# A change to a kernel

A Trainium2 kernel in raw Bass for eight cores. Each change is traced through the code before it is run; then its result is given, and at the end why.

## The inputs

From the reference program:

~~~python
D_MODEL = 2048
BATCH = 4
SEQ = 2048
DEPTH = 1
DEC_BATCH = 32
DEC_SEQ = 4
PAST_LEN = 8192
HEAD_DIM = 128
H_A = 8
H_B = 4
C_B = 128
H_M = 4
W_A = H_A * HEAD_DIM
W_B = H_B * C_B
W_M = H_M * HEAD_DIM
MIX_WIDTH = W_A + W_B + W_M
D_FF = 5632
DILATED = ((128, 1), (512, 4), (2048, 16))
WIN_MAX = 2048
BLK = 128
CHUNK = 128
N_MEM = 256
N_BUCKETS = 32
REL_MAX_DIST = WIN_MAX
EPS = 1e-6
SCALE = HEAD_DIM ** -0.5
IN_SPLITS = (W_A, 2 * W_A, 3 * W_A, 3 * W_A + W_B, 3 * W_A + 2 * W_B)
IN_WIDTH = 3 * W_A + 2 * W_B + W_M
def setup_inputs(seed: int = 0) -> dict:
    key = jax.random.key(seed)
    keys = iter(jax.random.split(key, 40))
    def nrm(shape, scale=1.0):
        return scale * jax.random.normal(next(keys), shape, jnp.float32)
    def gain(shape):
        return 1.0 + 0.05 * nrm(shape)
    w_buf = min(WIN_MAX, PAST_LEN)
    return {
        'x_prompt': nrm((BATCH, SEQ, D_MODEL)),
        'x_sample': nrm((DEC_BATCH, DEC_SEQ, D_MODEL)),
        'cache_win_k': nrm((DEPTH, DEC_BATCH, w_buf, H_A, HEAD_DIM)),
        'cache_win_v': nrm((DEPTH, DEC_BATCH, w_buf, H_A, HEAD_DIM)),
        'cache_mem_k': nrm((DEPTH, DEC_BATCH, N_MEM, H_M, HEAD_DIM)),
        'cache_mem_v': nrm((DEPTH, DEC_BATCH, N_MEM, H_M, HEAD_DIM)),
        'mem_prompt': nrm((BATCH, N_MEM, D_MODEL)),
        'rel_bias': nrm((N_BUCKETS, H_A), 0.5),
        'g_ffn1': gain((DEPTH, D_MODEL)),
        'w1_gate': nrm((DEPTH, D_MODEL, D_FF), D_MODEL ** -0.5),
        'w1_up': nrm((DEPTH, D_MODEL, D_FF), D_MODEL ** -0.5),
        'w1_down': nrm((DEPTH, D_FF, D_MODEL), D_FF ** -0.5),
        'g_mix': gain((DEPTH, D_MODEL)),
        'w_in': nrm((DEPTH, D_MODEL, IN_WIDTH), D_MODEL ** -0.5),
        'g_qa': gain((DEPTH, HEAD_DIM)),
        'g_ka': gain((DEPTH, HEAD_DIM)),
        'g_sgu': gain((DEPTH, H_B, C_B)),
        'w_sgu': nrm((DEPTH, H_B, CHUNK, CHUNK), CHUNK ** -0.5),
        'b_sgu': 1.0 + 0.1 * nrm((DEPTH, H_B, CHUNK)),
        'g_qm': gain((DEPTH, HEAD_DIM)),
        'g_mem': gain((DEPTH, D_MODEL)),
        'w_mem_kv': nrm((DEPTH, D_MODEL, 2 * W_M), D_MODEL ** -0.5),
        'g_km': gain((DEPTH, HEAD_DIM)),
        'g_mix_out': gain((DEPTH, MIX_WIDTH)),
        'w_out': nrm((DEPTH, MIX_WIDTH, D_MODEL), MIX_WIDTH ** -0.5),
        'g_ffn2': gain((DEPTH, D_MODEL)),
        'w2_gate': nrm((DEPTH, D_MODEL, D_FF), D_MODEL ** -0.5),
        'w2_up': nrm((DEPTH, D_MODEL, D_FF), D_MODEL ** -0.5),
        'w2_down': nrm((DEPTH, D_FF, D_MODEL), D_FF ** -0.5),
    }
~~~

## The kernel

This version passes the check below. Parts that the changes do not touch are left out, as marked.

~~~python
import contextlib
import numpy as np
import concourse.bass as bass
import concourse.mybir as mybir
from concourse.bass_utils import run_bass_kernel_spmd
F32 = mybir.dt.float32
BF16 = mybir.dt.bfloat16
AF = mybir.ActivationFunctionType
ALU = mybir.AluOpType
AX = mybir.AxisListType
NCORES = 8
D = 2048
NCH = 16
DFF = 5632
NF = 44
TP = 1024
TS = 16
# ... lines 18 to 24 left out
T2 = [(0, 512), (512, 512)]
# ... lines 26 to 63 left out
        self.full = {}
        self.freed = {}
# ... lines 66 to 69 left out
        before = self.holder[b]
        self.count[by] = self.count.get(by, 0) + 1
        self.bank[label] = b
        self.freed[label] = self.count[by]
# ... lines 74 to 91 left out
class Kernel:
# ... lines 93 to 96 left out
        self.banks = Banks()
# ... lines 98 to 100 left out
    def declare(self):
        def din(name, shape):
            return self.nc.dram_tensor(name, list(shape), F32, kind="ExternalInput").ap()
        def dout(name, shape):
            return self.nc.dram_tensor(name, list(shape), F32, kind="ExternalOutput").ap()
        def dscr(name, shape, dt):
            return self.nc.dram_tensor(name, list(shape), dt).ap()
        self.xpT, self.xmT, self.memT = din("xpT", [NCH, 128, T]), din("xmT", [NCH, 128, TP]), din("memT", [NCH, 128, 256])
        self.w1gu, self.w1d = din("w1gu", [NF, 128, 4096]), din("w1d", [8, 128, NF, 256])
        self.w2gu, self.w2d = din("w2gu", [NF, 128, 4096]), din("w2d", [8, 128, NF, 256])
        self.win, self.wout, self.wmem = din("win", [18, 128, 4096]), din("wout", [8, 128, 4096]), din("wmem", [4, 128, 4096])
        self.pbias = din("pbias", [8, 128, NPB])
# ... lines 113 to 119 stand in the diff
        self.kvp_k, self.kvp_v = dscr("kvp_k", [8, 128, TP], BF16), dscr("kvp_v", [8, TP, 128], BF16)
        self.kvl_v = dscr("kvl_v", [8, TP, 128], BF16)
        self.mkv = dscr("mkv", [128, 2048], BF16)
        self.hscr = dscr("hscr", [NCH, 128, T], F32)
    def layout(self):
# ... lines 125 to 129 left out
        al = at(0)
# ... lines 131 to 134 left out
        self.RST = [al([T], F32) for _ in range(2)]
        self.rsc = al([10], F32)
        self.sq = [al([512], BF16) for _ in range(3)]
        self.sg = [al([512], F32) for _ in range(3)]
        self.rstd = self.sg
# ... lines 140 to 146 stand in the diff
        self.RA = al([NCH, T], BF16)
        b_off = al.off
# ... lines 149 to 153 left out
        for p, off in (("P0", b_off), ("P1", a_off), ("P2", a_off)):
            al = at(off)
            self.ACTB[p] = al([8, T], BF16)
            self.WD[p] = [al([8, 256], BF16) for _ in range(2)]
            spare[p] = al.off
        self.XN = {"P0": self.RA, "P1": self.RB, "P2": self.RB}
        self.CAT = self.RA
        al = at(spare["P0"])
        self.memN = al([NCH, 256], BF16)
        assert al.off <= r_off
        al = at(free_off)
        self.memX = [al([2, 256], F32) for _ in range(2)]
        self.zm = al([2, 256], F32)
        self.rsm = al([2], F32)
        self.mkb = [al([512], BF16) for _ in range(2)]
        self.mvf = al([2, 512], F32)
        self.mvb = al([2, 512], BF16)
        al = at(free_off)
        self.KS = al([8, TS], F32)
        self.vsa = al([1024], F32)
# ... lines 174 to 180 stand in the diff
        self.qsh = al([12, TS, 2], BF16)
        self.lgn = al([3, 128], F32)
# ... lines 183 to 186 left out
        al = at(spare["P1"])
# ... lines 188 to 191 left out
        assert al.off <= b_off
        al = at(r_off)
        self.KT = al([8, 2 * TP], BF16)
        self.V1 = [al([9, 128], BF16) for _ in range(2)]
        self.V4 = [al([3, 4, 128], BF16) for _ in range(2)]
        self.V16 = [al([16, 128], BF16) for _ in range(2)]
        pb_off = al.off
        self.PB = [al([NPB], F32) for _ in range(2)]
        self.WT = al([4, 128], BF16)
        self.bsgu = al([512], F32)
        assert al.off <= free_off
        al = at(r_off)
        self.zsv = al([8, 256], F32)
        self.vtok = [al([8, 256], BF16) for _ in range(2)]
        self.zsq = al([256], F32)
        self.ssv = al([16], F32)
        assert al.off <= r_off + 5 * TP
        al = at(pb_off)
        self.mkT = al([4, 256], BF16)
        self.mvtok = al([2, 512], BF16)
# ... lines 212 to 219 stand in the diff
        self.Pt = [al([512], BF16) for _ in range(4)]
        self.rden = [al([512], F32) for _ in range(2)]
        assert al.off <= z_off
        al = at(z_off)
        self.Z = [al([512], F32) for _ in range(6)]
        al = at(z_off)
        self.u = [al([TP], F32) for _ in range(2)]
        self.obf = [al([512], F32) for _ in range(2)]
        al = at(z_off)
        self.hb = [al([T], F32) for _ in range(2)]
    def semaphores(self):
# ... lines 231 to 233 left out
        self.psum_full = sem("psum_full")
        self.freed_by = {n: sem("freed_" + n) for n in ("act", "dve", "st", "sma", "smd")}
        self.act_freed, self.dve_freed, self.st_freed = self.freed_by["act"], self.freed_by["dve"], self.freed_by["st"]
        self.sma_freed, self.smd_freed = self.freed_by["sma"], self.freed_by["smd"]
        self.wr_in = [sem("wr_in%d" % i) for i in range(4)]
# ... lines 239 to 247 left out
        self.nb_out, self.vb_out = [sem("nb_out%d" % i) for i in range(2)], [sem("vb_out%d" % i) for i in range(2)]
# ... lines 249 to 257 left out
        self.vbf_set = sem("vbf_set")
        self.vf_out, self.vbf_out = [sem("vf_out%d" % i) for i in range(2)], [sem("vbf_out%d" % i) for i in range(2)]
# ... lines 260 to 269 left out
    def build(self):
        self.tables()
        with self.nc.Block() as block:
            @block.tensor
            def _(e):
                self.pe(e)
            @block.scalar
            def _(e):
                self.act(e)
            @block.vector
            def _(e):
                self.dve(e)
            @block.gpsimd
            def _(e):
                self.pool(e)
            @block.sync
            def _(e):
# ... lines 287 to 333 left out
        self.slab_of = {}
        self.slab_end = {}
# ... lines 336 to 434 left out
        bank, before = self.banks.take(label, by, b)
# ... lines 436 to 440 left out
        self.banks.full[label] = self.banks.n
    def bank_of(self, label):
        return self.PS[self.banks.bank[label]]
# ... lines 444 to 467 left out
        for ti in range(len(tiles)):
            self.group(e, (name, ti), "st", banks[ti])
    def norm_add_pe(self, e, name, tiles, c, ti):
        n = tiles[ti][1]
        m = self.square_pe(e, (name, c, ti), self.bank_of((name, ti)), n, 2048, c == 0, c == NCH - 1)
        if c == NCH - 1:
            self.complete(m, (name, ti))
            self.rst_no[name, ti] = self.n_rst
            self.n_rst += 1
# ... lines 477 to 487 left out
    def xn_act(self, e, name, c, t0, n, ti):
        which, _, xn = self.norm_of(name)
# ... lines 490 to 492 left out
    def rst_act(self, e, name, ti, t0, n):
        _, rst, _ = self.norm_of(name)
# ... lines 495 to 497 left out
        e.wait_ge(self.st_freed, self.banks.freed[name, ti])
# ... lines 499 to 504 left out
    def ffn_pe(self, e, p, tiles, norm, nxt, stat_banks):
        XN, ACTB, WD = self.XN[p], self.ACTB[p], self.WD[p]
        nt = len(tiles)
# ... lines 508 to 511 left out
        for gi, (g0, gn) in enumerate(FGROUPS):
            for f, ti in self.units(p, gi, tiles):
# ... lines 514 to 518 left out
                if ti == 0:
                    e.wait_ge(self.wr_in[q % 4], 16 * (q // 4 + 1))
                for k in range(2):
                    label = (p, "gu"[k], f, ti)
                    ps = self.group(e, label, "dve")
                    for ko in range(NCH):
                        if f == 0 and k == 0:
                            if p == "P0":
                                e.wait_ge(self.xnd_set, ti * NCH + ko + 1)
                            else:
                                e.wait_ge(self.xn_set, self.xn_no[norm, ko, ti])
# ... lines 530 to 545 left out
            for ds in range(8):
                d = self.wd_of[p, g0, ds]
                e.wait_ge(self.wd_in[d % 2], 16 * (d // 2 + 1))
                for j in range(2):
                    for ti, (t0, n) in enumerate(tiles):
                        if ds == 0 and j == 0:
                            e.wait_ge(self.dve_freed, self.banks.freed[p, "u", g0 + gn - 1, ti])
# ... lines 553 to 563 left out
    def ffn_act(self, e, p, tiles, nxt):
        nt = len(tiles)
        pl = 0
        for gi, (g0, gn) in enumerate(FGROUPS):
            for f, ti in self.units(p, gi, tiles):
# ... lines 569 to 577 left out
                e.wait_ge(self.dve_freed, self.banks.freed[p, "g", f, ti])
# ... lines 579 to 582 left out
            for ds in range(8):
                if gi == LAST and nxt is not None:
                    for m in (ds * 2, ds * 2 + 1):
                        for ti, (t0, n) in enumerate(tiles):
                            e.wait_ge(self.dve_freed, self.banks.freed[p, "d", g0, m, ti])
# ... lines 588 to 593 left out
    def ffn_dve(self, e, p, tiles, norm, which):
        nt = len(tiles)
        _, rst, _ = self.norm_of(norm)
        pl = 0
        for gi, (g0, gn) in enumerate(FGROUPS):
            for f, ti in self.units(p, gi, tiles):
# ... lines 600 to 612 left out
                e.tensor_tensor(out=sg[:, :n], in0=self.bank_of(gate)[:, :n], in1=rst[:, t0:t0 + n], op=ALU.mult).then_inc(self.dve_freed, 1)
# ... lines 614 to 617 left out
                e.tensor_tensor(out=self.ACTB[p][:, f - g0, t0:t0 + n], in0=sg[:, :n], in1=self.bank_of(up)[:, :n],
                                op=ALU.mult).then_inc(self.dve_freed, 1)
# ... lines 620 to 622 left out
            for ds in range(8):
                for m in (ds * 2, ds * 2 + 1):
                    for ti, (t0, n) in enumerate(tiles):
                        d = (p, "d", g0, m, ti)
                        e.wait_ge(self.psum_full, self.banks.full[d])
                        e.scalar_tensor_tensor(out=self.R[:, m, t0:t0 + n], in0=self.bank_of(d)[:, :n], scalar=0.5,
                                               in1=self.R[:, m, t0:t0 + n], op0=ALU.mult, op1=ALU.add).then_inc(self.dve_freed, 1)
                self.steps_dve(e, p, pl)
                pl += 1
    def slabs_pool(self, e, last):
        while self.n_loaded <= min(last, len(self.slab_src) - 1):
            q = self.n_loaded
            if q >= 4:
                e.wait_ge(self.psum_full, self.slab_end[q - 4])
            e.dma_start(out=self.WR[q % 4].rearrange("p a b -> p (a b)"), in_=self.slab_src[q]).then_inc(self.wr_in[q % 4], 16)
            self.n_loaded += 1
    def wd_pool(self, e, p, wd, g0, gn, ds):
        d = self.wd_of[p, g0, ds]
# ... lines 641 to 647 stand in the diff
        e.dma_start(out=self.WD[p][d % 2][:, :gn, :], in_=wd[ds, :, g0:g0 + gn, :]).then_inc(self.wd_in[d % 2], 16)
    def ffn_pool(self, e, p, wd):
        pl = 0
        for g0, gn in FGROUPS:
            for f in range(g0, g0 + gn):
                self.slabs_pool(e, self.slab_of[p, f])
# ... lines 654 to 658 left out
            self.slabs_pool(e, self.slab_of[p, g0 + gn - 1] + 3)
            self.tiles_pool(e, p, pl)
            self.slabs_pool(e, self.slab_of[p, g0 + gn - 1] + 4)
# ... lines 662 to 666 left out
        for ti, (t0, n) in enumerate(T3):
# ... lines 668 to 682 left out
    def steps_pe(self, e, p, pl):
        for name, i in self.steps[p].get(pl, ()):
# ... lines 685 to 697 left out
            elif name == "mk":
                q = self.slab_of["mk", i]
                ps = self.group(e, ("mk", i), "smd", 7)
                e.wait_ge(self.wr_in[q % 4], 16 * (q // 4 + 1))
# ... lines 702 to 711 left out
            elif name == "mv":
                q = self.slab_of["mv", i]
                ps = self.group(e, ("mv", i), "smd", 7)
                e.wait_ge(self.wr_in[q % 4], 16 * (q // 4 + 1))
# ... lines 716 to 723 left out
    def steps_act(self, e, p, pl):
        for name, i in self.steps[p].get(pl, ()):
# ... lines 726 to 732 left out
            elif name == "mrs":
# ... lines 734 to 736 left out
                e.wait_ge(self.sma_freed, self.banks.freed["nM"])
                e.activation(out=r, in_=r, func=AF.Exp, scale=-0.5).then_inc(self.rstm_set, 1)
            elif name == "mksq":
                e.wait_ge(self.smd_freed, self.banks.freed["mk", i])
                self.square_act(e, ("mk", i), self.zm.rearrange("p a b -> p (a b)"), 512)
            elif name == "mkrs":
# ... lines 743 to 747 left out
                e.wait_ge(self.sma_freed, self.banks.freed["mkst", i])
# ... lines 749 to 751 left out
    def steps_dve(self, e, p, pl):
        for name, i in self.steps[p].get(pl, ()):
# ... lines 754 to 768 left out
            elif name == "mv":
                e.wait_ge(self.psum_full, self.banks.full["mv", i])
                e.wait_ge(self.smd_freed, self.banks.freed["rsm"])
# ... lines 772 to 775 left out
                if i == 1:
                    e.wait_ge(self.smd_freed, self.banks.freed["mv", 1])
# ... lines 778 to 780 left out
    def prev_pe(self, e):
        XN = self.RA
        for i in range(26):
            if i < 24:
# ... lines 785 to 787 left out
                if ti == 0 and h % 2 == 0:
                    e.wait_ge(self.wr_in[q % 4], 16 * (q // 4 + 1))
                ps = self.group(e, ("zk", i), "dve")
                for ko in range(NCH):
                    if h == 0:
                        e.wait_ge(self.xn_set, self.xn_no["n1P", ko, ti])
                    m = e.matmul(ps[:, :n], lhsT=self.WR[q % 4][:, ko, (h % 2) * 128:(h % 2) * 128 + 128], rhs=XN[:, ko, t0:t0 + n],
                                 start=(ko == 0), stop=(ko == NCH - 1))
                self.complete(m, ("zk", i))
                self.slab_end[q] = self.banks.n
# ... lines 798 to 805 left out
        ps = self.group(e, "rsp", "dve")
        e.wait_ge(self.rst_set, self.rst_no["n1P", 2] + 1)
        for b in range(9):
            nt = 128 if b < 8 else TS
            m = e.matmul(ps[:nt, b:b + 1], lhsT=self.RST[1][0:1, b * 128:b * 128 + nt], rhs=self.onef[0:1, 0:1], start=True, stop=True)
        self.complete(m, "rsp")
        self.norm_begin_pe(e, "n0", T2, [6, 7])
        for c in range(NCH):
# ... lines 814 to 832 stand in the diff
            if i < 24:
                n = T3[i % 3][1]
                e.wait_ge(self.dve_freed, self.banks.freed["zk", i])
# ... lines 836 to 838 left out
        for c in range(NCH):
            if c % 2 == 0:
                e.wait_ge(self.x_in[c // 2], 32)
            for ti, (t0, n) in enumerate(T2):
                self.xn_act(e, "n0", c, t0, n, ti)
        for ti, (t0, n) in enumerate(T2):
            self.rst_act(e, "n0", ti, t0, n)
    def rstd_act(self, e, label, n, used):
# ... lines 847 to 851 left out
        e.activation(out=r, in_=self.bank_of(label)[:, :n], func=AF.Ln, bias=self.epsc[:, 0:1], scale=1.0).then_inc(self.act_freed, 1)
        e.wait_ge(self.act_freed, self.banks.freed[label])
        e.activation(out=r, in_=r, func=AF.Exp, scale=-0.5).then_inc(self.rstd_set, 1)
    def prev_dve(self, e):
# ... lines 856 to 860 left out
        e.tensor_copy(out=self.XNS, in_=self.RA[:, :, TP:T]).then_inc(self.xns_set, 1)
        for i in range(27):
            if i < 24:
# ... lines 864 to 867 left out
                e.tensor_tensor(out=self.Zp[i % 6][:, :n], in0=self.bank_of(("zk", i))[:, :n], in1=rst[:, t0:t0 + n],
                                op=ALU.mult).then_inc(self.dve_freed, 1)
            if i >= 3:
# ... lines 871 to 880 left out
                else:
                    e.scalar_tensor_tensor(out=self.nb[h % 2][:, t0:TP], in0=z[:, :TP - t0], scalar=gka, in1=r[:, :TP - t0],
                                           op0=ALU.mult, op1=ALU.mult)
                    e.scalar_tensor_tensor(out=self.KS[:, h, :], in0=z[:, TP - t0:n], scalar=gka, in1=r[:, TP - t0:n],
                                           op0=ALU.mult, op1=ALU.mult).then_inc(self.kn_set, 1)
        e.wait_ge(self.psum_full, self.banks.full["rsp"])
# ... lines 887 to 903 stand in the diff
            e.wait_ge(self.sq_full, self.sq_no["n1P", 2 * j + 1, 2] + 1)
            e.dma_start(out=self.R[:, 2 * j:2 * j + 2, 0:TP], in_=self.xmT[2 * j:2 * j + 2].rearrange("c p t -> p c t")).then_inc(self.x_in[j], 16)
        for h in range(8):
            e.wait_ge(self.kn_set, 3 * h + 3)
# ... lines 908 to 919 stand in the diff
            i = self.n_tile
# ... lines 921 to 934 stand in the diff
        e.dma_start(out=self.o_cv, in_=self.zsr[:TS, :]).then_inc(self.smp_out, 16)
    def smp_pe(self, e, name, i):
        if name == "qp":
            q = self.slab_of["qp", i]
            W = self.WR[q % 4]
# ... lines 940 to 943 left out
            e.wait_ge(self.wr_in[q % 4], 16 * (q // 4 + 1))
            if i < 8:
                for j in range(2):
                    c = 2 * i + j
                    for ko in range(NCH):
                        m = e.matmul(self.bank_of("qc")[:, c * TS:(c + 1) * TS], lhsT=W[:, ko, j * 128:(j + 1) * 128], rhs=self.XNS[:, ko, :],
                                     start=(ko == 0), stop=(ko == NCH - 1))
            else:
                for ko in range(NCH):
                    m = e.matmul(self.bank_of("qr")[:TS, (i - 8) * 256:(i - 7) * 256], lhsT=self.XNS[:, ko, :], rhs=W[:, ko, :],
                                 start=(ko == 0), stop=(ko == NCH - 1))
# ... lines 955 to 1023 left out
    def smp_act(self, e, name, i):
        if name == "qsq":
            e.wait_ge(self.smd_freed, self.banks.freed["qc"])
# ... lines 1027 to 1031 left out
        elif name == "qrs":
# ... lines 1033 to 1035 left out
            e.wait_ge(self.sma_freed, self.banks.freed["qst"])
# ... lines 1037 to 1048 left out
    def smp_dve(self, e, name, i):
        zq, zsr, qsh = self.zq, self.zsr[:TS, :], self.qsh
        g3 = lambda a: a.rearrange("p (g c) -> p g c", g=4)
# ... lines 1052 to 1058 stand in the diff
            e.tensor_scalar(out=zsr, in0=self.bank_of("qr")[:TS, :], scalar1=self.rsc[:TS, 8:9], scalar2=None, op0=ALU.mult).then_inc(self.smd_freed, 1)
            e.wait_ge(self.smd_freed, self.banks.freed["qr"])
            s = e.tensor_tensor(out=self.zsr2[:TS, :], in0=zsr, in1=zsr, op=ALU.mult)
            self.smp_then(e, s)
            e.tensor_reduce(out=self.ssr[:TS, 0:4], in_=g3(self.zsr2[:TS, :]), axis=AX.X, op=ALU.add).then_inc(self.ssr_set, 1)
# ... lines 1064 to 1078 left out
        elif name == "newp":
# ... lines 1080 to 1085 left out
            e.wait_ge(self.smd_freed, self.banks.freed["new"])
            e.tensor_tensor(out=zq[:, 12:16, :], in0=self.den[:, 0:4, :], in1=zq[:, 12:16, :], op=ALU.mult)
        elif name == "newr":
            e.wait_ge(self.lgn_exp, 1)
            e.tensor_reduce(out=self.pn[:TS, :], in_=self.lgn[:TS, :, :].rearrange("p c x -> p x c"), axis=AX.X, op=ALU.add).then_inc(self.pn_set, 1)
        elif name == "lg":
# ... lines 1092 to 1095 left out
            e.tensor_reduce(out=self.lg.rearrange("p a b -> p (a b)"), in_=ps.rearrange("p (x l) -> p x l", l=2), axis=AX.X, op=ALU.add).then_inc(self.smd_freed, 1)
            e.wait_ge(self.smd_freed, self.banks.freed["lgt", i])
# ... lines 1098 to 1101 left out
        elif name == "fin":
            O, X = self.bank_of("O"), self.bank_of("DEN")
# ... lines 1104 to 1127 left out
    def item_slab(self, kind, h):
        return self.slab_of["X", {"QM": 16, "K": 4, "Q": 0}[kind] + h // 2]
    def mix_plan(self):
        plan, done = [], 0
        def att(n):
            nonlocal done
# ... lines 1134 to 1140 stand in the diff
        for i in range(40):
            plan.append(("z", i))
# ... lines 1143 to 1159 left out
        before = []
# ... lines 1161 to 1176 left out
        assert squares == 30
# ... lines 1178 to 1184 left out
    def mix_pe(self, e):
        XN = self.RB
        items = self.mix_items()
# ... lines 1188 to 1196 stand in the diff
                if kind == "w" and i == 0:
# ... lines 1198 to 1206 stand in the diff
                ps = self.group(e, "rsx", "dve")
                for b in range(8):
# ... lines 1209 to 1212 left out
            elif kind == "u":
                g, ti = i // 2, i % 2
                t0, n = T2[ti]
                q = self.slab_of["X", 12 + g // 2]
                if i % 4 == 0:
                    e.wait_ge(self.wr_in[q % 4], 16 * (q // 4 + 1))
                ps = self.group(e, ("U", g, ti), "dve")
                for ko in range(NCH):
                    m = e.matmul(ps, lhsT=self.WR[q % 4][:, ko, (g % 2) * 128:(g % 2) * 128 + 128], rhs=XN[:, ko, t0:t0 + n],
                                 start=(ko == 0), stop=(ko == NCH - 1))
                self.complete(m, ("U", g, ti))
                self.slab_end[q] = self.banks.n
# ... lines 1225 to 1233 left out
            elif kind == "z":
# ... lines 1235 to 1237 left out
                if ti == 0 and h % 2 == 0:
                    e.wait_ge(self.wr_in[q % 4], 16 * (q // 4 + 1))
# ... lines 1240 to 1259 left out
            elif kind == "mo":
                h = i // 2
                e.wait_ge(self.act_freed, self.banks.freed["ms", i, 1])
# ... lines 1263 to 1285 left out
    def mix_act(self, e):
        e.wait_ge(self.ks_out, 32)
        e.wait_ge(self.smp_out, 16)
        e.wait_ge(self.dve_freed, self.banks.freed["rsx"])
        self.rstd_base = 24
# ... lines 1291 to 1302 stand in the diff
                    e.wait_ge(self.vtok_set, 1)
                e.wait_ge(self.psum_full, self.banks.full["w", s, b])
                e.activation(out=self.zsv[:, b, :], in_=self.bank_of(("w", s, b))[:, 0:256], func=AF.Identity,
                             scale=self.rsc[:, b:b + 1]).then_inc(self.act_freed, 1)
# ... lines 1307 to 1311 left out
            elif kind == "z":
                e.wait_ge(self.dve_freed, self.banks.freed["z", i])
                self.square_act(e, ("sz", i), self.Z[i % 6], 512)
            elif kind == "st":
                self.rstd_act(e, ("sz", i), 512, self.zn_set)
            elif kind == "ms":
# ... lines 1318 to 1324 stand in the diff
                    e.wait_ge(self.psum_full, self.banks.full["ms", i, mt])
                    e.activation(out=self.Pt[(2 * i + mt) % 4], in_=self.bank_of(("ms", i, mt)), func=AF.Exp, scale=SCALE).then_inc(self.act_freed, 1)
            elif kind == "mo":
                r = self.rden[i % 2]
                if i >= 2:
                    e.wait_ge(self.dve_freed, self.banks.freed["mo", i - 2])
                e.wait_ge(self.psum_full, self.banks.full["md", i])
                e.activation(out=r, in_=self.bank_of(("md", i)), func=AF.Ln).then_inc(self.act_freed, 1)
                e.wait_ge(self.act_freed, self.banks.freed["md", i])
# ... lines 1334 to 1336 left out
            elif kind == "cq":
                c, ti = self.early_square(i)
                t0, n = T3[ti]
                if i == 0:
                    e.wait_ge(self.dve_freed, self.banks.freed["mo", 7])
# ... lines 1342 to 1345 left out
            elif kind == "cn":
# ... lines 1347 to 1354 left out
                e.wait_ge(self.sma_freed, self.banks.freed[label])
                e.activation(out=r, in_=r, func=AF.Exp, scale=-0.5).then_inc(self.rstd_set, 1)
    def mix_dve(self, e):
# ... lines 1358 to 1361 left out
        e.tensor_copy(out=self.CAT[:, :, TP:T], in_=self.CATS).then_inc(self.cats_set, 1)
        e.wait_ge(self.psum_full, self.banks.full["rsx"])
        e.tensor_copy(out=self.rsc[:, 0:8], in_=self.bank_of("rsx")[:, 0:8]).then_inc(self.dve_freed, 1)
# ... lines 1365 to 1375 stand in the diff
                                    in1=self.mc[:, M_TRIU:M_TRIU + 128].unsqueeze(1).to_broadcast([128, 4, 128]), op=ALU.mult).then_inc(self.wt_set, 1)
            elif kind == "w":
                e.wait_ge(self.act_freed, self.banks.freed["w", s, b])
# ... lines 1379 to 1384 left out
                e.tensor_reduce(out=self.ssv[:, 2 * b:2 * b + 2], in_=self.zsq.rearrange("p (g c) -> p g c", g=2), axis=AX.X, op=ALU.add).then_inc(self.zsq_set, 1)
# ... lines 1386 to 1389 left out
            elif kind == "u":
                g, ti = i // 2, i % 2
                t0, n = T2[ti]
# ... lines 1393 to 1399 left out
                e.tensor_tensor(out=self.u[g % 2][:, t0:t0 + n], in0=self.bank_of(("U", g, ti)), in1=rst[:, t0:t0 + n], op=ALU.mult).then_inc(self.dve_freed, 1)
            elif kind == "mix":
                for ti, (t0, n) in enumerate(T2):
# ... lines 1403 to 1406 left out
                    e.scalar_tensor_tensor(out=self.obf[ti].rearrange("p (j t) -> p j t", j=4), in0=self.bank_of(label).rearrange("p (j t) -> p j t", j=4),
                                           scalar=self.cst[:, C_GSGU + i:C_GSGU + i + 1],
                                           in1=self.bsgu[:, i * 128:(i + 1) * 128].unsqueeze(1).to_broadcast([128, 4, 128]),
                                           op0=ALU.mult, op1=ALU.add).then_inc(self.dve_freed, 1)
                    e.wait_ge(self.dve_freed, self.banks.freed[label])
                    e.tensor_tensor(out=self.CAT[:, 8 + i, t0:t0 + n], in0=self.obf[ti], in1=self.u[i % 2][:, t0:t0 + n], op=ALU.mult).then_inc(self.catb_set, 1)
            elif kind == "z":
# ... lines 1414 to 1418 left out
                e.tensor_tensor(out=self.Z[i % 6], in0=self.bank_of(("z", i)), in1=rst[:, T2[ti][0]:T2[ti][0] + 512], op=ALU.mult).then_inc(self.dve_freed, 1)
# ... lines 1420 to 1437 left out
            elif kind == "mo":
# ... lines 1439 to 1441 left out
                e.tensor_tensor(out=self.CAT[:, 12 + h, ti * 512:ti * 512 + 512], in0=self.bank_of(("mo", i)), in1=self.rden[i % 2], op=ALU.mult).then_inc(self.dve_freed, 1)
# ... lines 1443 to 1452 left out
            elif kind == "cg":
# ... lines 1454 to 1457 left out
                    x = e.tensor_scalar(out=self.CAT[:, c, t0:t0 + n], in0=self.CAT[:, c, t0:t0 + n], scalar1=self.cst[:, C_G + 32 + c:C_G + 33 + c],
                                        scalar2=None, op0=ALU.mult)
# ... lines 1460 to 1476 stand in the diff
                e.wait_ge(self.zn_set, i + 1)
                e.dma_start(out=self.o_wkT[h, :, ti * 512:ti * 512 + 512], in_=self.Z[i % 6]).then_inc(self.zn_out[i % 6], 16)
# ... lines 1479 to 1481 left out
            if kind == "K" and ti == 1 and h >= 2:
                self.head_sp(e, h)
# ... lines 1484 to 1490 stand in the diff
        e.dma_start(out=self.bsgu, in_=self.d_mc[:, M_BSGU:M_BSGU + 512]).then_inc(self.mc_in, 16)
        e.dma_start(out=self.mkT.rearrange("p a b -> p (a b)"), in_=self.mkv[:, 0:1024]).then_inc(self.mkv_in, 16)
        e.dma_start(out=self.mvtok.rearrange("p a b -> p (a b)"), in_=self.mkv[:, 1024:2048]).then_inc(self.mkv_in, 16)
        e.dma_start(out=self.KT[:, :, 0:TP], in_=self.kvp_k.rearrange("h d t -> d h t")).then_inc(self.kt_in, 16)
    def head_sp(self, e, h):
# ... lines 1496 to 1502 left out
        e.dma_start(out=self.V1[i][:, 0, :], in_=self.kvp_v[h, 896:1024, :]).then_inc(self.head_in[i], 16)
        e.dma_start(out=self.V1[i][:, 1:9, :], in_=self.kvl_v[h].rearrange("(t p) c -> p t c", p=128)).then_inc(self.head_in[i], 16)
        e.dma_start(out=self.V4[i][:, 0, :, :], in_=self.kvp_v[h, 512:1024, :].rearrange("(i r) c -> i r c", r=4)).then_inc(self.head_in[i], 16)
        for a in range(2):
            e.dma_start(out=self.V4[i][:, 1 + a, :, :], in_=self.kvl_v[h, a * 512:(a + 1) * 512, :].rearrange("(i r) c -> i r c", r=4)).then_inc(self.head_in[i], 16)
        e.dma_start(out=self.V16[i][0:64, :, :], in_=self.kvp_v[h].rearrange("(i r) c -> i r c", r=16)).then_inc(self.head_in[i], 16)
        e.dma_start(out=self.V16[i][64:128, :, :], in_=self.kvl_v[h].rearrange("(i r) c -> i r c", r=16)).then_inc(self.head_in[i], 16)
# ... lines 1510 to 1575 left out
    def attn_dve(self, e, t):
        if t == 0:
            e.wait_ge(self.act_freed, self.act_before)
            for half in range(2):
                e.memset(self.PS[4 + half][:, :], 0.0)
# ... lines 1581 to 1587 stand in the diff
                pb = self.PB[h % 2]
                if it == 0:
# ... lines 1590 to 1594 left out
                if it in (0, 1, 6, 7):
                    c = B_1A if it == 0 else B_1B
                    e.scalar_tensor_tensor(out=tm, in0=ps, scalar=SCALE, in1=pb[:, c:c + 512], op0=ALU.mult, op1=ALU.add).then_inc(self.dve_freed, 1)
                else:
                    r, c, n = (8, B_16, 64) if it in (4, 5) else (2, B_4A if it < 4 else B_4B, 256)
                    e.scalar_tensor_tensor(out=tm.rearrange("p (r c) -> p r c", r=r), in0=ps.rearrange("p (r c) -> p r c", r=r), scalar=SCALE,
                                           in1=pb[:, c:c + n].unsqueeze(1).to_broadcast([128, r, n]), op0=ALU.mult, op1=ALU.add).then_inc(self.dve_freed, 1)
# ... lines 1602 to 1611 left out
    def attn_act(self, e, t):
        if t < 84:
            if t < 80:
                e.wait_ge(self.dve_freed, self.banks.freed["s", t])
# ... lines 1616 to 1622 left out
    def half_act(self, e, h, half):
        if h == 0:
            e.wait_ge(self.dve_freed, self.banks.freed["mo", 7])
# ... lines 1626 to 1634 left out
        for c, ti in self.late_squares()[part]:
# ... lines 1636 to 1652 left out
        self.banks.use = [0, 1, 2, 3, 4]
        for ti in range(3):
            self.out_group(e, 0, ti, "ob", range(8, 16))
        self.late_pe(e, 1)
        for ti in range(3):
# ... lines 1658 to 1666 left out
    def out_group(self, e, m, ti, part, chunks):
        t0, n = T3[ti]
        q = self.slab_of["O", m // 2]
        if m % 2 == 0 and ti == 0 and part == "ob":
            e.wait_ge(self.wr_in[q % 4], 16 * (q // 4 + 1))
        if m == 0 and part == "ob":
            e.wait_ge(self.catn_set, 3 + ti + 1)
        ps = self.group(e, (part, m, ti), "dve")
        for ko in chunks:
# ... lines 1676 to 1678 left out
        self.slab_end[q] = self.banks.n
    def out_act(self, e):
# ... lines 1681 to 1683 left out
        for c, ti in early:
# ... lines 1685 to 1689 left out
        for c, ti in late:
# ... lines 1691 to 1694 left out
        for ti, (t0, n) in enumerate(T3):
            r = self.RST[0][:, t0:t0 + n]
            e.wait_ge(self.dve_freed, self.banks.freed["cl", ti])
# ... lines 1698 to 1704 left out
        for ti, (t0, n) in enumerate(T3):
            self.rst_act(e, "n2", ti, t0, n)
    def out_dve(self, e):
        for ti, (t0, n) in enumerate(T3):
# ... lines 1709 to 1714 left out
        for ti in range(3):
            self.out_b_dve(e, 0, ti)
        for ti, (t0, n) in enumerate(T3):
            e.wait_ge(self.psum_full, self.banks.full["cl", ti])
            e.tensor_tensor(out=self.RST[0][:, t0:t0 + n], in0=self.bank_of(("cl", ti))[:, :n], in1=self.RST[0][:, t0:t0 + n], op=ALU.add).then_inc(self.dve_freed, 1)
# ... lines 1720 to 1723 left out
        for ti in range(3):
# ... lines 1725 to 1729 left out
    def out_b_dve(self, e, m, ti):
# ... lines 1731 to 1734 left out
        e.tensor_tensor(out=self.R[:, m, t0:t0 + n], in0=self.bank_of(("ob", m, ti))[:, :n], in1=self.hb[m % 2][:, t0:t0 + n],
                        op=ALU.add).then_inc(self.dve_freed, 1)
    def out_a_dve(self, e, m, ti):
# ... lines 1738 to 1745 left out
        e.tensor_tensor(out=tm, in0=self.bank_of(("oa", m, ti))[:, :n], in1=self.RST[0][:, t0:t0 + n], op=ALU.mult).then_inc(self.dve_freed, 1)
        e.wait_ge(self.dve_freed, self.banks.freed["oa", m, ti])
        e.tensor_tensor(out=self.R[:, m, t0:t0 + n], in0=tm, in1=self.R[:, m, t0:t0 + n], op=ALU.add).then_inc(self.hr_set, 1)
    def out_sp(self, e):
# ... lines 1750 to 1753 left out
        for m in range(16):
            if m >= 2:
                e.wait_ge(self.dve_freed, self.banks.freed["ob", m - 2, 2])
            e.dma_start(out=self.hb[m % 2], in_=self.hscr[m]).then_inc(self.h_in[m % 2], 16)
    def store_sp(self, e):
        for m in range(16):
            e.wait_ge(self.dve_freed, self.banks.freed["P2", "d", FGROUPS[-1][0], m, 2])
# ... lines 1761 to 1841 left out
        for half in range(2):
# ... lines 1843 to 1852 left out
        b, half = c // 2, c % 2
# ... lines 1854 to 1883 left out
        b, half = c // 2, c % 2
# ... lines 1885 to 1903 left out
~~~

## The check

Each version is built for the chip and then run in the instruction-level simulator with its race detector on. The run must end, and the outputs must be finite and agree with the reference within bounds. A version can fail by a data race, a semaphore race, a deadlock, NaN or inf, wrong values, a read of memory that it has not written, or a refusal by the build. The simulator fills memory that was never written with NaN and refuses most reads of bytes that still belong to an earlier tile. The race detector takes semaphore waits and drains, with what follows from them, as order. Queue order serves between TensorE's matmuls and transposes, except in the row-tile case below; on another engine it does not order a compute instruction's write after an earlier compute instruction's read, whatever the distance. It also counts as data races, when nothing orders them, two engines on one PSUM bank and 32-partition quadrant, reads included; two matmuls from different row tiles of one tiling mode into one bank and quadrant; and two Pool instructions in which different Q7 cores both read or both write the same 16 partitions, the cores being counted from each operand's start partition. A wait on an engine's compute instruction covers its earlier compute instructions. Most reads of SBUF or PSUM bytes last written under another tensor's name are refused, padding included.

## Change 1, to the kernel above

~~~diff
--- before.py
+++ after.py
@@ -113,7 +113,7 @@
         self.ctile = din("ctile", [80, 128, 1024])
         self.d_cst, self.d_sc, self.d_mc = din("cst", [128, NCST]), din("sc", [128, NSC]), din("mc", [128, NMC])
         self.yT = dout("yT", [NCH, 128, T])
-        self.o_wkT, self.o_wv = dout("o_wkT", [8, 128, TP]), dout("o_wv", [4, 8, 128, 256])
+        self.o_wkT, self.o_wv = dout("o_wkT", [8, 128, TP]), dout("o_wv", [2, 8, 128, 512])
         self.o_wks, self.o_wvs = dout("o_wks", [128, 128]), dout("o_wvs", [TS, 1024])
         self.o_mkT, self.o_mv = dout("o_mkT", [2, 128, 512]), dout("o_mv", [2, 128, 512])
         self.o_cv = dout("o_cv", [TS, 512])
@@ -140,7 +140,8 @@
         self.XNS = al([NCH, TS], BF16)
         self.CATS = al([NCH, TS], BF16)
         wr_off = al.off
-        self.WR = [al([NCH, 256], BF16) for _ in range(4)]
+        self.WR2 = [al([2, NCH, 256], BF16) for _ in range(2)]
+        self.WR = [self.WR2[i // 2][:, i % 2] for i in range(4)]
         at_wr = at(wr_off)
         self.WP = [at_wr([32, 128], BF16) for _ in range(4)]
         a_off = al.off
@@ -174,7 +175,7 @@
         kv_off = al.off
         self.Zp = [al([348], F32) for _ in range(6)]
         self.nb = [al([TP], BF16) for _ in range(2)]
-        self.vb = [al([4, 256], BF16) for _ in range(2)]
+        self.vb = [al([2, 512], BF16) for _ in range(2)]
         al = at(kv_off)
         self.tile = [al([8, 128], BF16) for _ in range(6)]
         self.zq = al([16, TS], F32)
@@ -212,8 +213,8 @@
         al = at(pb_off + NPB)
         self.mc = al([NMC], F32)
         al = at(free_off)
-        self.vf = [al([4, 256], F32) for _ in range(2)]
-        self.vbf = [al([4, 256], BF16) for _ in range(2)]
+        self.vf = [al([2, 512], F32) for _ in range(2)]
+        self.vbf = [al([2, 512], BF16) for _ in range(2)]
         z_off = al.off
         al = at(free_off)
         self.tmp = [al([512], F32) for _ in range(2)]
@@ -641,7 +642,7 @@
         if d >= 2:
             e.wait_ge(self.psum_full, self.wd_end[d - 2])
         if g0 == 0 and ds < 2 and p == "P1":
-            e.wait_ge(self.psum_full, self.banks.full["vp", 3, 8])
+            e.wait_ge(self.psum_full, self.banks.full["vp", 1, 8])
             e.wait_ge(self.xns_set, 1)
         if g0 == 0 and ds < 2 and p == "P2":
             e.wait_ge(self.psum_full, self.banks.full["oa", 15, 2])
@@ -814,19 +815,22 @@
             for ti in range(2):
                 self.n_xn += 1
                 self.xn_no["n0", c, ti] = self.n_xn
-        for v in range(36):
+        for v in range(18):
             s, b = v // 9, v % 9
             nt = 128 if b < 8 else TS
-            q = self.slab_of["PK", 4 + s]
+            q = self.slab_of["PK", 4 + 2 * s]
+            assert q % 2 == 0
             if b == 0:
-                e.wait_ge(self.wr_in[q % 4], 16 * (q // 4 + 1))
+                for k in (q, q + 1):
+                    e.wait_ge(self.wr_in[k % 4], 16 * (k // 4 + 1))
             ps = self.group(e, ("vp", s, b), "dve")
             for ko in range(NCH):
-                m = e.matmul(ps[:nt, 0:256], lhsT=XN[:, ko, b * 128:b * 128 + nt], rhs=self.WR[q % 4][:, ko, :], start=(ko == 0), stop=(ko == NCH - 1))
+                m = e.matmul(ps[:nt, :], lhsT=XN[:, ko, b * 128:b * 128 + nt], rhs=self.WR2[q % 4 // 2][:, :, ko, :], start=(ko == 0), stop=(ko == NCH - 1))
             self.complete(m, ("vp", s, b))
-            self.slab_end[q] = self.banks.n
-            if v >= 4:
-                self.norm_add_pe(e, "n0", T2, (v - 4) // 2, (v - 4) % 2)
+            self.slab_end[q] = self.slab_end[q + 1] = self.banks.n
+            if v >= 2:
+                for ti in range(2):
+                    self.norm_add_pe(e, "n0", T2, v - 2, ti)
     def prev_act(self, e):
         self.rstd_base = 0
         for i in range(26):
@@ -887,17 +891,17 @@
         e.tensor_copy(out=self.rsc[:, 0:8], in_=self.bank_of("rsp")[:, 0:8])
         e.tensor_copy(out=self.rsc[:TS, 8:9], in_=self.bank_of("rsp")[:TS, 8:9]).then_inc(self.dve_freed, 1)
         e.wait_ge(self.dve_freed, self.banks.freed["rsp"])
-        for s in range(4):
+        for s in range(2):
             for b in range(9):
-                u = s * 2 + b // 4
-                if b in (0, 4) and u >= 2:
-                    e.wait_ge(self.vb_out[u % 2], 32 * (u // 2))
+                u = s * 4 + b // 2
+                if b in (0, 2, 4, 6) and u >= 2:
+                    e.wait_ge(self.vb_out[u % 2], 64 * (u // 2))
                 e.wait_ge(self.psum_full, self.banks.full["vp", s, b])
                 if b < 8:
-                    e.tensor_scalar(out=self.vb[u % 2][:, b % 4, :], in0=self.bank_of(("vp", s, b))[:, 0:256], scalar1=self.rsc[:, b:b + 1],
+                    e.tensor_scalar(out=self.vb[u % 2][:, b % 2, :], in0=self.bank_of(("vp", s, b)), scalar1=self.rsc[:, b:b + 1],
                                     scalar2=None, op0=ALU.mult).then_inc(self.dve_freed, 1)
                 else:
-                    e.tensor_scalar(out=self.vsa[:TS, s * 256:(s + 1) * 256], in0=self.bank_of(("vp", s, b))[:TS, 0:256],
+                    e.tensor_scalar(out=self.vsa[:TS, s * 512:(s + 1) * 512], in0=self.bank_of(("vp", s, b))[:TS, :],
                                     scalar1=self.rsc[:TS, 8:9], scalar2=None, op0=ALU.mult).then_inc(self.dve_freed, 1)
     def prev_sp(self, e):
         for j in range(8):
@@ -908,12 +912,12 @@
             e.dma_start(out=self.kvp_k[h], in_=self.nb[h % 2]).then_inc(self.nb_out[h % 2], 16)
         e.dma_start(out=self.o_wks, in_=self.KS.rearrange("p a b -> p (a b)")).then_inc(self.ks_out, 16)
         for u in range(8):
-            s, half = u // 2, u % 2
-            e.wait_ge(self.dve_freed, self.banks.freed["vp", s, half * 4 + 3])
-            for j in range(2):
-                e.dma_start(out=self.kvp_v[2 * s + j, half * 512:(half + 1) * 512, :].rearrange("(b p) c -> p b c", p=128),
+            s, b = u // 4, u % 4 * 2
+            e.wait_ge(self.dve_freed, self.banks.freed["vp", s, b + 1])
+            for j in range(4):
+                e.dma_start(out=self.kvp_v[4 * s + j, b * 128:(b + 2) * 128, :].rearrange("(b p) c -> p b c", p=128),
                             in_=self.vb[u % 2][:, :, j * 128:(j + 1) * 128]).then_inc(self.vb_out[u % 2], 16)
-        e.wait_ge(self.dve_freed, self.banks.freed["vp", 3, 8])
+        e.wait_ge(self.dve_freed, self.banks.freed["vp", 1, 8])
         e.dma_start(out=self.o_wvs, in_=self.vsa[:TS, :]).then_inc(self.ks_out, 16)
     def tiles_pool(self, e, p, pl):
         while p == "P1" and self.n_tile < 80 and self.tile_place[self.n_tile] <= pl:
@@ -921,14 +925,14 @@
             if i == 0:
                 for k in range(2):
                     e.wait_ge(self.nb_out[k], 64)
-                    e.wait_ge(self.vb_out[k], 128)
+                    e.wait_ge(self.vb_out[k], 256)
                 e.wait_ge(self.kn_set, 24)
             if i >= 6:
                 e.wait_ge(self.tile_used, i - 5)
             e.dma_start(out=self.tile[i % 6].rearrange("p a b -> p (a b)"), in_=self.ctile[i]).then_inc(self.tile_in[i % 6], 16)
             self.n_tile += 1
     def smp_sp(self, e):
-        e.wait_ge(self.psum_full, self.banks.full["vp", 3, 8])
+        e.wait_ge(self.psum_full, self.banks.full["vp", 1, 8])
         e.wait_ge(self.xns_set, 1)
         e.dma_start(out=self.sc, in_=self.d_sc).then_inc(self.sc_in, 16)
         e.wait_ge(self.row_set, 1)
@@ -1052,7 +1056,7 @@
         if name == "qz":
             for k in range(2):
                 e.wait_ge(self.nb_out[k], 64)
-                e.wait_ge(self.vb_out[k], 128)
+                e.wait_ge(self.vb_out[k], 256)
             e.wait_ge(self.psum_full, self.banks.full["qp", 9])
             e.tensor_tensor(out=zq, in0=self.bank_of("qc")[:, 0:256].rearrange("p (a b) -> p a b", a=16),
                             in1=self.RST[1][:, TP:T].unsqueeze(1).to_broadcast([128, 16, TS]), op=ALU.mult).then_inc(self.smd_freed, 1)
@@ -1134,7 +1138,7 @@
             for t in range(done, min(done + n, 84)):
                 plan.append(("a", t))
             done = min(done + n, 84)
-        for v in range(32):
+        for v in range(16):
             plan.append(("v", v))
             if v == 2:
                 plan.append(("rs", 0))
@@ -1188,9 +1192,10 @@
         for kind, i in self.plan:
             if kind in ("v", "w"):
                 s, b = i // 8, i % 8
-                q = self.slab_of["X", (8 if kind == "v" else 14) + s]
+                q = self.slab_of["X", 8 + 2 * s if kind == "v" else 14 + s]
                 if b == 0:
-                    e.wait_ge(self.wr_in[q % 4], 16 * (q // 4 + 1))
+                    for k in (q, q + 1) if kind == "v" else (q,):
+                        e.wait_ge(self.wr_in[k % 4], 16 * (k // 4 + 1))
                 if kind == "v" and i == 0:
                     for ko in range(NCH):
                         e.wait_ge(self.xn_set, self.xn_no["n1", ko, 1])
@@ -1198,9 +1203,15 @@
                     self.banks.use = [0, 1, 2]
                 ps = self.group(e, (kind, s, b), "act")
                 for ko in range(NCH):
-                    m = e.matmul(ps[:, 0:256], lhsT=XN[:, ko, b * 128:(b + 1) * 128], rhs=self.WR[q % 4][:, ko, :], start=(ko == 0), stop=(ko == NCH - 1))
+                    if kind == "v":
+                        assert q % 2 == 0
+                        m = e.matmul(ps, lhsT=XN[:, ko, b * 128:(b + 1) * 128], rhs=self.WR2[q % 4 // 2][:, :, ko, :], start=(ko == 0), stop=(ko == NCH - 1))
+                    else:
+                        m = e.matmul(ps[:, 0:256], lhsT=XN[:, ko, b * 128:(b + 1) * 128], rhs=self.WR[q % 4][:, ko, :], start=(ko == 0), stop=(ko == NCH - 1))
                 self.complete(m, (kind, s, b))
                 self.slab_end[q] = self.banks.n
+                if kind == "v":
+                    self.slab_end[q + 1] = self.banks.n
                 if kind == "v" and i == 0:
                     self.norm_rest_pe(e)
             elif kind == "rs":
@@ -1291,12 +1302,12 @@
         for kind, i in self.plan:
             s, b = i // 8, i % 8
             if kind == "v":
-                u = i // 4
-                if i % 4 == 0 and u >= 2:
+                u = i // 2
+                if i % 2 == 0 and u >= 2:
                     e.wait_ge(self.vf_out[u % 2], 16 * (u // 2))
-                    e.wait_ge(self.vbf_set, 4 * (u - 1))
+                    e.wait_ge(self.vbf_set, 2 * (u - 1))
                 e.wait_ge(self.psum_full, self.banks.full["v", s, b])
-                e.activation(out=self.vf[u % 2][:, b % 4, :], in_=self.bank_of(("v", s, b))[:, 0:256], func=AF.Identity,
+                e.activation(out=self.vf[u % 2][:, b % 2, :], in_=self.bank_of(("v", s, b)), func=AF.Identity,
                              scale=self.rsc[:, b:b + 1]).then_inc(self.act_freed, 1)
             elif kind == "w":
                 if i == 8:
@@ -1318,7 +1329,7 @@
                 if i == 0:
                     for j in range(2):
                         e.wait_ge(self.vf_out[j], 64)
-                        e.wait_ge(self.vbf_out[j], 128)
+                        e.wait_ge(self.vbf_out[j], 256)
                 if i >= 2:
                     e.wait_ge(self.psum_full, self.banks.full["mo", i - 2])
                 for mt in range(2):
@@ -1365,11 +1376,11 @@
         for kind, i in self.plan:
             s, b = i // 8, i % 8
             if kind == "v":
-                u = i // 4
-                if i % 4 == 0 and u >= 2:
-                    e.wait_ge(self.vbf_out[u % 2], 32 * (u // 2))
+                u = i // 2
+                if i % 2 == 0 and u >= 2:
+                    e.wait_ge(self.vbf_out[u % 2], 64 * (u // 2))
                 e.wait_ge(self.act_freed, self.banks.freed["v", s, b])
-                e.tensor_copy(out=self.vbf[u % 2][:, b % 4, :], in_=self.vf[u % 2][:, b % 4, :]).then_inc(self.vbf_set, 1)
+                e.tensor_copy(out=self.vbf[u % 2][:, b % 2, :], in_=self.vf[u % 2][:, b % 2, :]).then_inc(self.vbf_set, 1)
                 if i == 31:
                     e.wait_ge(self.mc_in, 32)
                     e.tensor_tensor(out=self.WT, in0=self.mc[:, M_WSGU:M_WSGU + 512].rearrange("p (g t) -> p g t", g=4),
@@ -1460,17 +1471,17 @@
                 x.then_inc(self.catg_set, 1)
     def mix_sp(self, e):
         for u in range(8):
-            s, half = u // 2, u % 2
-            e.wait_ge(self.act_freed, self.banks.freed["v", s, half * 4 + 3])
-            e.dma_start(out=self.o_wv[s, half * 4:half * 4 + 4].rearrange("b p c -> p b c"), in_=self.vf[u % 2]).then_inc(self.vf_out[u % 2], 16)
-            e.wait_ge(self.vbf_set, 4 * (u + 1))
-            for j in range(2):
-                e.dma_start(out=self.kvl_v[2 * s + j, half * 512:(half + 1) * 512, :].rearrange("(b p) c -> p b c", p=128),
+            s, b = u // 4, u % 4 * 2
+            e.wait_ge(self.act_freed, self.banks.freed["v", s, b + 1])
+            e.dma_start(out=self.o_wv[s, b:b + 2].rearrange("b p c -> p b c"), in_=self.vf[u % 2]).then_inc(self.vf_out[u % 2], 16)
+            e.wait_ge(self.vbf_set, 2 * (u + 1))
+            for j in range(4):
+                e.dma_start(out=self.kvl_v[4 * s + j, b * 128:(b + 2) * 128, :].rearrange("(b p) c -> p b c", p=128),
                             in_=self.vbf[u % 2][:, :, j * 128:(j + 1) * 128]).then_inc(self.vbf_out[u % 2], 16)
             if u == 3:
                 self.mixin_sp(e)
         for j in range(2):
-            e.wait_ge(self.vbf_out[j], 128)
+            e.wait_ge(self.vbf_out[j], 256)
         items = self.mix_items()
         for i, (kind, h, ti) in enumerate(items):
             if kind == "K":
@@ -1484,7 +1495,7 @@
     def mixin_sp(self, e):
         for i in range(2):
             e.wait_ge(self.nb_out[i], 64)
-            e.wait_ge(self.vb_out[i], 128)
+            e.wait_ge(self.vb_out[i], 256)
         e.wait_ge(self.m_back, 48)
         e.wait_ge(self.h_out, 16 * NCH)
         e.dma_start(out=self.mc, in_=self.d_mc).then_inc(self.mc_in, 16)
@@ -1581,7 +1592,7 @@
                 e.memset(self.PS[6 + half][:, :], 0.0).then_inc(self.od_zero, 1)
             for j in range(2):
                 e.wait_ge(self.vf_out[j], 64)
-                e.wait_ge(self.vbf_out[j], 128)
+                e.wait_ge(self.vbf_out[j], 256)
         if t < 84:
             if t < 80:
                 h, it = t // 10, t % 10
~~~

### Trace

**Step 1. Hunks in order.**
- declare: `o_wv` becomes `[2, 8, 128, 512]`.
- layout: two buffers `WR2` of `[2, NCH, 256]`, with `WR[i]` as views of them.
- layout: `vb`, `vf`, `vbf` go from `[4, 256]` to `[2, 512]`.
- wd_pool: label `("vp", 3, 8)` becomes `("vp", 1, 8)`.
- prev_pe: 18 groups of 512 columns over slab pairs, with n0 squares from `v >= 2`.
- prev_dve: `s` in 0..1, `u = s * 4 + b // 2`, `vb_out` waits by 64.
- prev_sp, tiles_pool, smp_sp: four stores per `u`, final count 256, new label.
- smp_dve "qz": 256.
- mix_plan: `range(32)` becomes `range(16)` for "v".
- mix_pe: "v" takes slab pairs 8+2s and full banks.
- mix_act: `u = i // 2`, `vbf_set` wait 2(u-1); "ms" waits 256.
- mix_dve: `u = i // 2`, `vbf_out` by 64; `if i == 31:` is kept as context.
- mix_sp, mixin_sp, attn_dve: four stores per `u`, counts 256.

**Step 2. WR2 views.** `self.WR2[i // 2][:, i % 2]` gives `[128, NCH, 256]`. Slots 0 and 1 are the halves of `WR2[0]`, slots 2 and 3 those of `WR2[1]`. Bytes per partition: 4 x 16 x 256 x 2 = 32768 before, 2 x 2 x 16 x 256 x 2 = 32768 after. `a_off` does not move. Does the rhs see both slabs? For q % 4 = 2, `WR2[q % 4 // 2]` is `WR2[1]`, which holds slots 2 and 3, that is q and q+1. The pair needs q even, which `assert q % 2 == 0` enforces; the base numbering itself is left out. The pool writes through `self.WR[q % 4]`, a view of the same tensor, so the name agrees.

**Step 3. The wide matmul.** `rhs=self.WR2[...][:, :, ko, :]` has dims 2 (step 4096 elements) and 256 (step 1), so 512 moving columns from partition dim 0. The output is 512 fp32, exactly one 2 KiB bank, which is the limit the PSUM page of the Trainium skill gives. Steps stay inside the tensor's row. Legal.

**Step 4. Slab waits and releases.** At b == 0 PE waits `wr_in` for q and q+1. After each group `self.slab_end[q] = self.slab_end[q + 1] = self.banks.n`, so the last value, at b = 8, governs both slots. The pool's reload of q+4 and q+5 waits for that count. In mix_pe, `slab_end[q + 1]` is set for "v" and "w" keeps its single slab. Closed for the printed part; the calls that drive `slabs_pool` during the mix are left out.

**Step 5. n0 squares.** Formerly v = 4..35 gave (v-4)//2, so c 0..15 with two tiles each. Now v = 2 gives c = 0 and v = 17 gives c = 15, both tiles each time. There are 32 squares in the same order, (c,0) then (c,1).

**Step 6. vb ring.** DVE at s=0, b=0: u=0, no wait. At b=4: u=2, wait `vb_out[0]` >= 64. SP at u=0 posts four DMAs of 16 each, making 64. At s=1, b=6: u=7, wait 64*3 = 192 on slot 1, from u = 1, 3, 5. The end is 256 per slot, matching the constants in tiles_pool, "qz" and mixin_sp. At b=8 the computed u is not used by a wait, and `vsa[:TS, s*512:(s+1)*512]` fills 0..1023. The SP store covers heads 4s..4s+3, rows b*128 to (b+2)*128, after `freed["vp", s, b + 1]`; u=7 takes blocks 6 and 7. Every head and row is written once.

**Step 7. vf and vbf rings.** ACT at i=4: u=2, waits `vf_out[0]` >= 16 and `vbf_set` >= 2, that is, the copies of i = 0 and 1 are done. At i=14: u=7, `vbf_set` >= 12, the copies up to u=5. DVE at i=4 waits `vbf_out[0]` >= 64; SP's u=0 gives 64. SP at u waits `vbf_set` >= 2(u+1); the last is 16, and DVE performs 16 copies. Totals 64 and 256 agree with "ms", mix_sp and attn_dve. The `o_wv` slice `[s, b:b + 2]` reordered is `[128, 2, 512]`, matching `vf`. No fault in these counts.

**Step 8. Banks around "rs".** Plan order is still v0, v1, v2, rs. ACT waits `freed["rsx"]` before its first evacuation, so three banks plus one are held, the same depth as before and independent of the width of each group.

**Step 9. The kept constant in mix_dve.** The branch reads:
`if i == 31:` / `e.wait_ge(self.mc_in, 32)` / `e.tensor_tensor(out=self.WT, in0=self.mc[:, M_WSGU:...` ... `.then_inc(self.wt_set, 1)`.
It stands inside `if kind == "v":`. Who gives i there? `for v in range(16): plan.append(("v", v))`. First trip i=0, middle i=8, last i=15. In the earlier plan the last was 31, so the branch ran once, after the final copy. Now no "v" item has i = 31. Could another kind reach it? "w" and "z" are separate `elif` arms, so "z" with i = 31 does not enter. The DVE therefore emits neither the masked multiply into `WT` nor its increment.

**Step 10. What depends on it.** `WT` is the masked spatial weight, `[4, 128]` BF16, written on no other printed line; `wt_set` is incremented on no other printed line. The consumer is the "mix" kind's matmul, whose result DVE reads as `bank_of(label)` with `bsgu` and `u`. The PE lines between 1225 and 1233 are left out, so the exact wait is not seen. `wt_set` exists as a semaphore attached to the DVE write, and a PE read of DVE output needs a wait that covers the write in the race-free kernel, since engines are unsynchronised; likely it is this one. A wait for `wt_set` >= 1 now never comes true. PE stops there, the DVE "mix" arm's input bank never fills, and ACT, SP and the pool stall behind them.

**Step 11. Secondary effect.** `wait_ge(self.mc_in, 32)` also vanishes from DVE, and it ordered the DMA into `bsgu`. The DVE "mix" arm reads `bsgu`. That read follows a psum wait on the mix matmul, which the stalled PE never completes, so a race there is not reached if the wait exists. Were there no wait on `wt_set`, PE would read `WT` bytes that the masked multiply never wrote.

**Step 12. Weighing.** The ring counts, shapes, slab pairs and norm schedule hold. The stale `i == 31` is certain on every schedule: `WT` is not produced and `wt_set` stays at 0. The likeliest first symptom is a hang at the wait for `wt_set`. The forecast is a deadlock.

Verdict before the run: it deadlocks (chance of passing: 2 in 100).

### Result

The version deadlocked.

~~~text
DeadlockException: Deadlock detected!
simulate(): machine quiescent with 5 timeline(s) still parked — deadlock:
  Core 0: SP is stuck at I-34494 (EventSemaphore, just before kernel.py:1514): wt_set (Sem179) is 0 and must be >= 1. Nothing found on this core adds to it.
  Core 0: DVE is stuck at I-30943 (EventSemaphore, just before kernel.py:1608): head_in0 (Sem197) is 0 and must be >= 128. SP I-34495 (DMACopy, kernel.py:1514) would add 16, but comes 1 instruction after I-34494, where SP is stuck; 31 more instructions would add to it.
  Core 0: ACT is stuck at I-26811 (EventSemaphore, just before kernel.py:1630): freed_dve (Sem104) is 989 and must be >= 990. DVE I-30945 (TensorScalarPtr, kernel.py:1608) would add 1, but comes 2 instructions after I-30943, where DVE is stuck; 769 more instructions would add to it.
  Core 0: PL is stuck at I-34056 (EventSemaphore, just before kernel.py:638): psum_full (Sem102) is 1100 and must be >= 1124. PE I-15029 (Matmult, kernel.py:1539) would add 1, but comes 5 instructions after I-15024, where PE is stuck; 838 more instructions would add to it.
  Core 0: PE is stuck at I-15024 (EventSemaphore, just before kernel.py:1539): head_in0 (Sem197) is 0 and must be >= 128. SP I-34495 (DMACopy, kernel.py:1514) would add 16, but comes 1 instruction after I-34494, where SP is stuck; 31 more instructions would add to it.
~~~

## Trying a fix

Step 9 found this fault. SP's wait for `wt_set` to be at least 1 stays at 0, with nothing adding to it; `head_in0` then starves DVE and PE. The last "v" item is 15, so the branch must test 15, where `WT` is still built once.

~~~diff
--- before.py
+++ after.py
@@ -1382,5 +1382,5 @@
                 e.wait_ge(self.act_freed, self.banks.freed["v", s, b])
                 e.tensor_copy(out=self.vbf[u % 2][:, b % 2, :], in_=self.vf[u % 2][:, b % 2, :]).then_inc(self.vbf_set, 1)
-                if i == 31:
+                if i == 15:
                     e.wait_ge(self.mc_in, 32)
                     e.tensor_tensor(out=self.WT, in0=self.mc[:, M_WSGU:M_WSGU + 512].rearrange("p (g t) -> p g t", g=4),
~~~

Item 15 is the last "v" copy, so the multiply runs once and `wt_set` reaches 1. Its wait for `mc_in` at 32 is safe: SP calls `mixin_sp` after u = 3, which needs only eight copies. No space total changes. The remaining risk is a fault that the stall hid, such as a left-out host line that unpacks `o_wv` by its old shape, or another unseen constant. The printed ring counts agree, so a pass is likely. Chance of passing: 85 in 100.

The patched version passed the check.

The pass confirms that testing 15 ends the deadlock and that `o_wv` is unpacked correctly; the patched version was not run on a chip. The patch cures the fault, restoring the multiply and the `mc_in` wait without extra order, and gives nothing up. The forecast's "only eight copies" holds for the count of copies: SP waits for `vbf_set` at 8 at u = 3, before item 15. It is not the only condition, since `mixin_sp` also waits for `nb_out`, `vb_out`, `m_back` and `h_out`, and none of these is raised by the later "v" copies. No printed place needs the same mend.

## Why change 1 failed

A wait whose only increment is not emitted cannot end: the rule follows from the code and the message. Before the change, `range(32)` made 31 the index of the last "v" copy, so the guarded branch was emitted once. The loop bound and the test agreed only by that shared number. A chip would hang too, since SP would wait on a semaphore nothing raises (not run).

The trace in hindsight. The forecast of a deadlock was right, and Step 9 decided it.

Step 10 has the chain wrong. "PE stops there" is false: SP is the engine stuck on `wt_set`, and PE is stuck on `head_in0`, 0 of 128. "ACT, SP and the pool stall behind them" is false for SP, behind which PE and DVE wait. The step guessed at left-out PE lines; SP's wait is in left-out lines too, and only the message shows it. Step 11's "stalled PE" rests on the same guess.

The counts of Steps 2, 6 and 7 hold: 32768 bytes, 64 x 3 = 192, 256 per slot, `vbf_set` 2 and 12. The patched version keeps those counts and passes. Step 11's doubt over `bsgu` is closed there, because the `mc_in` wait returns with the branch.

To carry over. When a loop that feeds a plan is shortened, look in every engine's arm for that kind for tests on a fixed index that the new range no longer reaches or that now names another item, and list what each guarded branch writes, waits for and increments.
